# A change to a kernel

A Trainium2 kernel in Tile for eight cores. Each change is traced through the code before it is run; then its result is given, and at the end why.

## The inputs

From the reference program:

~~~python
D_MODEL = 1024
BATCH = 1
SEQ = 1024
DEPTH = 1
HEAD_DIM = 64
N_HEADS_A = 8
N_KV_A = 2
GQA_GROUP = N_HEADS_A // N_KV_A
N_HEADS_B = 8
WIDTH_A = N_HEADS_A * HEAD_DIM
WIDTH_B = N_HEADS_B * HEAD_DIM
KV_WIDTH_A = N_KV_A * HEAD_DIM
IN_WIDTH = WIDTH_A + 2 * KV_WIDTH_A + 3 * WIDTH_B
D_FF = 2816
CONV_WIDTH = 3
GRID_W = 64
ROPE_THETA = 10000.0
ROPE_AXIS_DIM = HEAD_DIM // 2
Q_BLOCK = 128
DIL_BLOCK = 64
DILATED_PATTERNS = ((128, 1), (512, 4), (2048, 16))
NORM_EPS = 1e-6
NEG_INF = -1e30
kernel_name = "hybrid_gqa_axialrope_dilated_alibi_convffn"
_drawn_inputs = setup_float32
def setup_float32(seed: int = 0) -> dict:
    key = jax.random.key(0)
    ks = jax.random.split(key, 16)
    f32 = jnp.float32
    def gain(k, n):
        return 1.0 + 0.05 * jax.random.normal(k, (n,), f32)
    return {
        "x": jax.random.normal(ks[0], (BATCH, SEQ, D_MODEL), f32),
        "norm1_g": gain(ks[1], D_MODEL),
        "w_in": jax.random.normal(ks[2], (D_MODEL, IN_WIDTH), f32) * D_MODEL ** -0.5,
        "qa_norm_g": gain(ks[3], HEAD_DIM),
        "ka_norm_g": gain(ks[4], HEAD_DIM),
        "qb_norm_g": gain(ks[5], HEAD_DIM),
        "kb_norm_g": gain(ks[6], HEAD_DIM),
        "outa_norm_g": gain(ks[7], WIDTH_A),
        "outb_norm_g": gain(ks[8], WIDTH_B),
        "w_out": jax.random.normal(ks[9], (WIDTH_A + WIDTH_B, D_MODEL), f32) * (WIDTH_A + WIDTH_B) ** -0.5,
        "norm2_g": gain(ks[10], D_MODEL),
        "w_up": jax.random.normal(ks[11], (D_MODEL, 2 * D_FF), f32) * D_MODEL ** -0.5,
        "conv_w": jax.random.normal(ks[12], (CONV_WIDTH, 2 * D_FF), f32) * CONV_WIDTH ** -0.5,
        "conv_b": 0.02 * jax.random.normal(ks[13], (2 * D_FF,), f32),
        "w_down": jax.random.normal(ks[14], (D_FF, D_MODEL), f32) * D_FF ** -0.5,
    }
def setup_float32(seed=0):
    import zlib
    import numpy as np
    out = dict(_drawn_inputs(seed))
    spreads = {}
    factors = {'conv_b': 4.717}
    for name, (base, spread) in spreads.items():
        noise = np.random.default_rng([zlib.crc32(name.encode()), seed]).standard_normal(out[name].shape)
        drawn = base * np.exp(spread * noise) if base else spread * noise
        out[name] = __import__('jax').numpy.asarray(drawn.astype(out[name].dtype))
    for name, factor in factors.items():
        out[name] = (out[name] * factor).astype(out[name].dtype)
    return out
def setup_inputs():
    return {k: jnp.asarray(v).astype(jnp.bfloat16) for k, v in setup_float32(0).items()}
~~~

## The kernel

This version passes the check below. Parts that the changes do not touch are left out, as marked.

~~~python
import contextlib
import numpy as np
import concourse.bass as bass
from concourse import mybir
BF = mybir.dt.bfloat16
F32 = mybir.dt.float32
I32 = mybir.dt.int32
A = mybir.AluOpType
AF = mybir.ActivationFunctionType
AX = mybir.AxisListType
ET = mybir.EngineType
EPS = 1e-6
NEG = -1e30
LIMIT = 0x41A00000
GRP = [list(range(8))]
def input_shard_spec():
    return {}
def _bf16(a):
    return np.ascontiguousarray(a.astype(mybir.dt.np(BF)))
def _tables():
    rows = 1024 // 64
    row = np.repeat(np.arange(rows, dtype=np.float32), 64)
    col = np.tile(np.arange(64, dtype=np.float32), rows)
    inv = (np.float32(10000.0) ** (-np.arange(0, 32, 2, dtype=np.float32) / 32)).astype(np.float32)
    ar, ac = row[:, None] * inv[None], col[:, None] * inv[None]
    cr, sr, cc, sc = np.cos(ar), np.sin(ar), np.cos(ac), np.sin(ac)
    C = np.concatenate([cr, cr, cc, cc], 1)
    S = np.concatenate([-sr, sr, -sc, sc], 1)
# ... lines 29 to 42 left out
def kernel(tc, ins, outs):
    nc = tc.nc
    V, S, G, T = nc.vector, nc.scalar, nc.gpsimd, nc.tensor
# ... lines 46 to 51 left out
    def sbp(st, name, side="left", bufs=1):
        return st.enter_context(tc.sbuf_pool(name=name, bufs=bufs, side=side, reuse_waits="tile"))
    def psp(st, name, side="left", bufs=1):
        return st.enter_context(tc.psum_pool(name=name, bufs=bufs, side=side, reuse_waits="tile"))
    with es:
        cst = sbp(es, "cst")
        wts = sbp(es, "wts")
        ident = cst.tile([128, 128], BF, name="ident")
        vecT = cst.tile([128, 4, 44], F32, name="vecT")
        taps = cst.tile([128, 11, 4, 3, 33], BF, name="taps")
        gT = cst.tile([128, 3, 8], F32, name="gT")
        blk = cst.tile([128, 128], BF, name="blk")
        onesD = cst.tile([128, 128], BF, name="onesD")
        epsc = cst.tile([128, 1], F32, name="epsc")
        send = [cst.tile([128, 8, 66 + 2 * h], BF, name=f"send{h}") for h in range(2)]
        recv = [cst.tile([128, 8, 66 + 2 * h], BF, name=f"recv{h}") for h in range(2)]
        xown = [cst.tile([128, 8, 66 + 2 * h], BF, name=f"xown{h}") for h in range(2)]
        wout = wts.tile([128, 8, 1024], BF, name="wout")
        wup = [wts.tile([128, 8, 2, 256], BF, name=f"wup{i}") for i in range(11)]
# ... lines 71 to 74 left out
        p1 = sbp(eb, "p1")
        wk = sbp(eb, "wk", bufs=2)
        vec = att.tile([44, 4, 128], BF, name="vec")
        vg = att.tile([8, 3, 128], BF, name="vg")
        gq = p1.tile([128, 4, 64], BF, name="gq")
        gr = p1.tile([1, 4, 64], BF, name="gr")
        x_sb = p1.tile([128, 8, 1024], BF, name="x_sb")
        w_sb = p1.tile([128, 8, 6, 64], BF, name="w_sb")
        tab = p1.tile([128, 2, 8, 64], BF, name="tab")
        xT = p1.tile([128, 8, 1028], BF, name="xT")
        ropeC = p1.tile([128, 8, 2, 64], BF, name="ropeC")
        ropeS = p1.tile([128, 8, 2, 64], BF, name="ropeS")
        gsw = p1.tile([128, 2, 64], BF, name="gsw")
        ebt = att.tile([128, 640], BF, name="ebt")
        bias = att.tile([128, 640], BF, name="bias")
        def loadx(t0, n=1):
            nc.sync.dma_start(
                out=x_sb[:, t0 : t0 + n, :],
                in_=ins["x"][0, 128 * t0 : 128 * (t0 + n), :].rearrange("(t p) d -> p t d", p=128),
            )
        loadx(0)
        loadx(1)
        S.dma_start(out=ident[:], in_=d_id[:])
        S.dma_start(out=vg[0:8, 0, :], in_=ins["norm1_g"].rearrange("(j p) -> j p", p=128))
        for n, g in enumerate(["qa_norm_g", "qb_norm_g", "ka_norm_g", "kb_norm_g"]):
            G.dma_start(out=gr[:, n, :], in_=ins[g][:].rearrange("(o d) -> o d", o=1))
        S.preload_act_table_set("natural_log_exp_and_others")
        pid = nc.sync.partition_id()
        pidv = nc.vector.partition_id()
        wi = ins["w_in"]
        wqb = wi[:, 768:2304].rearrange("(k p) (i c) -> p k i c", p=128, i=3)
        wkv = wi[:, 512:768].rearrange("(k p) (i c) -> p k i c", p=128, i=2)
        wqa = wi[:, 0:512].rearrange("(k p) c -> p k c", p=128)
        for kk in range(2):
            ks = slice(4 * kk, 4 * kk + 4)
            nc.sync.dma_start(out=w_sb[:, ks, 0, :], in_=wqa[:, ks, bass.ds(pid * 64, 64)])
            for i in range(3):
                nc.sync.dma_start(out=w_sb[:, ks, 1 + 2 * i, :], in_=wqb[:, ks, i, bass.ds(pid * 64, 64)])
            for i in range(2):
                nc.sync.dma_start(out=w_sb[:, ks, 2 + 2 * i, :], in_=wkv[:, ks, i, bass.ds((pid // 4) * 64, 64)])
        nc.sync.dma_start(out=tab[:], in_=d_cs[:])
        for t in range(2, 8):
            loadx(t)
        nc.sync.dma_start(out=ebt[:], in_=d_exp[bass.ds(pid, 1), :, :].rearrange("o p f -> (o p) f"))
        nc.sync.dma_start(out=bias[:], in_=d_bias[bass.ds(pid, 1), :, :].rearrange("o p f -> (o p) f"))
        wo = ins["w_out"].rearrange("(two r p) n -> two p r n", two=2, p=64)
        for r in range(8):
            for two in range(2):
# ... lines 123 to 132 left out
        V.memset(blk[64:128, 64:128], 1.0 / 512)
        V.memset(onesD[:], 1.0 / 1024)
        V.memset(epsc[:], EPS)
        ec = contextlib.ExitStack()
        with ea:
            cc = ec.enter_context(tc.collective(replica_groups=GRP, shared_outs=[recv[0][:], recv[1][:]], sems=2))
            qTA = att.tile([128, 1024], BF, name="qTA")
            kTA = att.tile([128, 1024], BF, name="kTA")
            qTB = att.tile([128, 1024], BF, name="qTB")
            kTB = att.tile([128, 1024], BF, name="kTB")
            vv = att.tile([128, 8, 4, 64], BF, name="vv")
            vB4 = att.tile([128, 8, 128], BF, name="vB4")
            msx = p1.tile([128, 8], F32, name="msx")
            cab = att.tile([128, 2], F32, name="cab")
            cmx = att.tile([128, 1], F32, name="cmx")
            gab = p1.tile([128, 4, 64], F32, name="gab")
            gmx = p1.tile([128, 4], F32, name="gmx")
            gB = p1.tile([128, 64], BF, name="gB")
            gBT = att.tile([128, 1], F32, name="gBT")
# ... lines 152 to 159 left out
            G.dma_start(out=vec[0:44, 0:3, :], in_=ins["conv_w"].rearrange("w (j p) -> j w p", p=128))
            G.dma_start(out=vec[0:44, 3, :], in_=ins["conv_b"].rearrange("(j p) -> j p", p=128))
            for h in range(2):
                G.memset(send[h][:], 0.0)
            G.memset(vv[:, :, 1:3, :], 1.0)
            G.memset(vB4[:, :, 0:64], 1.0)
            G.memset(xT[:, :, 0:2], 0.0)
            G.memset(xT[:, :, 1026:1028], 0.0)
            man = lambda *e: tc.manual_schedule(engines=set(e))
            two = psp(es, "two", bufs=2)
            big = psp(ea, "big", "right", 2)
            po = psp(ea, "po", "right", 1)
            def bank():
                return two.tile([128, 512], F32, name="pt", tag="pt")
            def bankb():
                return two.tile([128, 8, 128], BF, name="ptb", tag="pt")
            def pair():
                return big.tile([128, 2, 512], F32, name="ps", tag="ps")
            def small(src, rows, n):
                ps = bankb()
                for s in range(n):
                    T.transpose(ps[:, s, 0:rows], src[0:rows, s, :], ident[0:rows, 0:rows])
                return ps[:, 0:n, 0:rows]
            def warm(n):
                ps = bank()
                for _ in range(n):
                    T.matmul(ps[:], ident[:], x_sb[:, 0, 0:512], start=True, stop=True)
            kr = kTB[:].rearrange("d (m r) -> d r m", r=4)
            qr = qTB[:].rearrange("d (m r) -> d r m", r=4)
            WIN = [
                [(1, 0, 0), (2, 0, 256), (0, 1, 0), (3, 1, 192), (4, 1, 384)],
                [(5, 0, 0), (6, 0, 256), (7, 1, 0), (4, 1, 192), (3, 1, 384)],
            ]
            mx = att.tile([128, 24], F32, name="mx")
            mxb = att.tile([128, 24], BF, name="mxb")
            rc = att.tile([128, 2, 512], F32, name="rc")
            rcb = [rc[:, i, :].bitcast(BF).rearrange("p (a b) -> p a b", a=2) for i in range(2)]
            rb = rc[0:1].rearrange("p a b -> p (a b)")
            def span(h, t):
                lo, hi = max(128 * t - 64, 512 * h, 0), min(128 * t + 192, 512 * h + 512)
                return lo, hi, lo - 128 * t + 64
            class Attention:
                def __init__(self, h, slow, o=None):
                    self.h, self.slow, self.o, self.P = h, slow, o or [None, None], {}
                    self.nB = 0
                    self.steps = [("a", 0), ("a", 1), ("a", 2), ("b1", 0), ("b2", 0), ("a", 3)]
                    if h:
                        self.steps = [("b1", 0), ("b2", 0), ("a", 0), ("a", 1), ("a", 2), ("a", 3)]
                def scores(self, n, weigh=True):
                    kind, i = self.steps[n]
                    h, slow, q0 = self.h, self.slow, 512 * self.h
                    ps = pair()
                    if slow:
                        P = rcb[n % 2]
                    else:
                        P = pap.tile([128, 2, 512], BF, name="P", tag="P")
                    self.P[n] = P
                    f = lambda ap: ap.rearrange("p a b -> p (a b)")
                    if kind == "a":
                        for u in range(2):
                            t = 2 * i + u
                            T.matmul(ps[:, u, :], kTA[:, 128 * t : 128 * t + 128], qTA[:, q0 : q0 + 512], start=True, stop=True)
                        S.activation(P[:], ps[:], AF.Exp)
                    elif kind == "b1":
                        for t, bk, off in WIN[h]:
                            lo, hi, e0 = span(h, t)
                            o = ps[:, bk, off : off + hi - lo]
                            T.matmul(o, kTB[:, 128 * t : 128 * t + 128], qTB[:, lo:hi], start=True, stop=not slow)
                            if slow:
                                T.matmul(o, ident[:], bias[:, e0 : e0 + hi - lo], start=False, stop=True)
                        S.activation(f(P[:])[:, 0:960], f(ps[:])[:, 0:960], AF.Exp)
                    else:
                        e0 = 256 + 128 * (1 - h)
                        for r in range(4):
                            for a in range(2):
                                o = ps[:, r // 2, 256 * (r % 2) + 128 * a : 256 * (r % 2) + 128 * a + 128]
                                T.matmul(
                                    o, kr[:, r, 128 * a : 128 * a + 128], qr[:, r, 128 * h : 128 * h + 128], start=True, stop=not slow
                                )
                                if slow:
                                    T.matmul(o, ident[:], bias[:, e0 + 128 * a : e0 + 128 * a + 128], start=False, stop=True)
                        S.activation(P[:], ps[:], AF.Exp)
                    if weigh:
                        self.weigh(n)
                def weigh(self, n):
# ... lines 245 to 247 left out
                    P = self.P[n]
# ... lines 249 to 263 left out
                def to_b(self, out, lhsT, rhs):
                    self.nB += 1
                    T.matmul(out, lhsT, rhs, start=(self.nB == 1), stop=(self.nB == 13), skip_group_check=True)
                def values(self, n):
                    kind, i = self.steps[n]
                    w = 0 if kind == "a" else 1
                    if self.o[w] is None:
                        self.o[w] = po.tile([128, 512], F32, name=f"o{w}", tag=f"o{w}")
                    oA, oB = self.o
                    h, q0, P = self.h, 512 * self.h, self.P.pop(n)
                    f = lambda ap: ap.rearrange("p a d -> p (a d)")
                    if kind == "a":
                        for u in range(2):
                            t = 2 * i + u
                            T.matmul(oA[:], f(vv[:, t, 0:2, :]), P[:, u, :], start=(t == 0), stop=(t == 7))
                    elif kind == "b1":
                        for t, bk, off in WIN[h]:
                            lo, hi, _e = span(h, t)
                            self.to_b(oB[:, lo - q0 : hi - q0], f(vv[:, t, 2:4, :]), P[:, bk, off : off + hi - lo])
                    else:
                        ov = oB[:].rearrange("p (m r) -> p r m", r=4)
                        for r in range(4):
                            for a in range(2):
                                c = 256 * (r % 2) + 128 * a
                                self.to_b(ov[:, r, :], vB4[:, 2 * r + a, :], P[:, r // 2, c : c + 128])
# ... lines 289 to 292 left out
                            self.values(n - 2)
                    self.values(4)
                    self.values(5)
            psP, qns, psTs, chain = {}, {}, {}, {}
            def turn(t):
                psT = psTs[t] = bankb()
                for k in range(8):
                    T.transpose(psT[:, k, :], x_sb[:, t, 128 * k : 128 * k + 128], ident[:])
            def evac(t):
                V.tensor_copy(xT[:, :, 2 + 128 * t : 130 + 128 * t], psTs.pop(t)[:])
            def sqx(t):
                scr = wk.tile([128, 1024], BF, name="scr")
                S.activation(scr[:], x_sb[:, t, :], AF.Square, accum_out=msx[:, t : t + 1])
            def project(t, k0=0, k1=8):
                if t % 2 == 0 and k0 == 0:
                    psP[t // 2] = pair()
                for k in range(k0, k1):
                    T.matmul(
                        psP[t // 2][:, t % 2, 0:384],
                        xT[:, k, 2 + 128 * t : 130 + 128 * t],
                        w_sb[:, k].rearrange("p i c -> p (i c)"),
                        start=(k == 0),
                        stop=(k == 7),
                    )
            def norms1(tp):
                t0 = 2 * tp
                ps = psP[tp]
                mm = wk.tile([128, 2, 5], F32, name="mm")
                e2 = wk.tile([128, 2], F32, name="e2")
                m4 = wk.tile([128, 2, 4], F32, name="m4")
                sq = wk.tile([128, 2, 256], BF, name="sq")
                r5 = wk.tile([128, 2, 5], F32, name="r5")
                S.activation(sq[:], ps[:, :, 0:256], AF.Square)
                V.tensor_scalar(mm[:, :, 4], msx[:, t0 : t0 + 2], 1.0 / 1024, EPS, A.mult, A.add)
                V.tensor_scalar(e2[:], msx[:, t0 : t0 + 2], EPS / 1024, EPS * EPS, A.mult, A.add)
                V.tensor_reduce(m4[:], sq[:].rearrange("p t (h d) -> p t h d", d=64), AX.X, A.add)
                V.scalar_tensor_tensor(
                    mm[:, :, 0:4], m4[:], 1.0 / 64, e2[:].unsqueeze(2).to_broadcast([128, 2, 4]), A.mult, A.add
                )
                chain[tp] = (mm, r5)
            def norms2(tp):
                mm, r5 = chain[tp]
                S.activation(mm[:], mm[:], AF.Ln)
                S.activation(r5[:], mm[:], AF.Exp, scale=-0.5)
            def norms3(tp):
                t0 = 2 * tp
                qn = qns[tp] = wk.tile([128, 2, 2, 2, 64], BF, name="qn")
                V.tensor_tensor(
                    qn[:].rearrange("p u n a d -> p u (n a) d"),
                    psP[tp][:, :, 0:256].rearrange("p u (h d) -> p u h d", d=64),
                    chain[tp][1][:, :, 0:4].unsqueeze(3).to_broadcast([128, 2, 4, 64]),
                    A.mult,
                )
                t1 = wk.tile([128, 4, 64], BF, name="t1")
                qa = qn[:, :, :, 0, :].rearrange("p u n d -> p (u n) d")
                (V if tp == 3 else G).tensor_tensor(t1[:], qa, ropeC[:, t0 : t0 + 2].rearrange("p u n d -> p (u n) d"), A.mult)
                chain[tp] += (t1, qa)
            def norms4(tp):
                t0 = 2 * tp
                mm, r5, t1, qa = chain[tp]
                V.tensor_tensor(
                    vv[:, t0 : t0 + 2, 0:4:3, :],
                    psP[tp][:, :, 256:384].rearrange("p u (h d) -> p u h d", d=64),
                    r5[:, :, 4:5].unsqueeze(3).to_broadcast([128, 2, 2, 64]),
                    A.mult,
                )
                t2 = wk.tile([128, 4, 64], BF, name="t2")
                hv = lambda ap: ap.rearrange("p u (b h i) -> p u b h i", b=2, h=2)
                for h in range(2):
                    V.tensor_tensor(
                        hv(t2[:])[:, :, :, h, :],
                        hv(qa)[:, :, :, 1 - h, :],
                        hv(ropeS[:, t0 : t0 + 2].rearrange("p u n d -> p (u n) d"))[:, :, :, h, :],
                        A.mult,
                    )
                V.tensor_tensor(qa, t1[:], t2[:], A.add)
            def turnq(tp):
                qn = qns[tp]
                psq = po.tile([128, 512], F32, name=f"o{tp % 2}", tag=f"o{tp % 2}")[:, 0:256].bitcast(BF)
                psq = psTs["q", tp] = psq.rearrange("p (n u c) -> p n u c", n=2, u=2)
                for u in range(2):
                    for n in range(2):
                        T.transpose(psq[:, n, u, :], qn[:, u, n].rearrange("p a d -> p (a d)"), ident[:])
            def evacq(tp):
                psq = psTs.pop(("q", tp))
                cs = slice(256 * tp, 256 * tp + 256)
                V.tensor_copy(qTA[0:64, cs], psq[0:64, 0].rearrange("p t c -> p (t c)"))
                V.tensor_copy(kTA[0:64, cs], psq[0:64, 1].rearrange("p t c -> p (t c)"))
                S.copy(qTB[0:64, cs], psq[64:128, 0].rearrange("p t c -> p (t c)"))
                S.mul(kTB[0:64, cs], psq[64:128, 1].rearrange("p t c -> p (t c)"), gBT[64:128, 0:1])
# ... lines 383 to 390 left out
            def evacv(a):
                V.tensor_copy(vB4[:].rearrange("p (r a) d -> p a r d", a=2)[:, a, :, 64:128], psTs.pop(("v", a)))
            def scale_w(E, k):
                w = w_sb[:, k].rearrange("p i c -> p (i c)")
                if E is S:
                    S.mul(w, w, gT[:, 0, k : k + 1])
                else:
                    E.tensor_scalar(w, w, gT[:, 0, k : k + 1], None, A.mult)
            with man(ET.PE, ET.Activation, ET.DVE):
                V.tensor_copy(gT[:, 0:1, :], small(vg[:, 0:1, :], 8, 1))
                sqx(0)
                turn(0)
                evac(0)
                pg = bank()
                T.matmul(pg[:, 0:256], onesD[0:1, :], gr[:].rearrange("o n d -> o (n d)"), start=True, stop=True)
                pgv = pg[:, 0:256].rearrange("p (n d) -> p n d", d=64)
                V.tensor_scalar(gq[:, 0:2, :], pgv[:, 0:2, :], 128.0, None, A.mult)
                V.tensor_scalar(gq[:, 2:4, :], pgv[:, 2:4, :], 1024.0, None, A.mult)
                turn(1)
                warm(5)
                evac(1)
                sqx(1)
                V.tensor_tensor(gB[:], gq[:, 1, :], gq[:, 3, :], A.mult)
                for k in range(4):
                    scale_w(V, k)
                project(0, 0, 4)
                V.scalar_tensor_tensor(gab[:], gq[:], -1.0, gq[:], A.mult, A.max)
                V.tensor_reduce(gmx[:], gab[:], AX.X, A.max)
                V.scalar_tensor_tensor(cab[:], gmx[:, 0:2], 64 * 1.02, gmx[:, 2:4], A.mult, A.mult)
                V.tensor_reduce(cmx[:], cab[:], AX.X, A.max)
                V.tensor_scalar(cab[:], cab[:], -1.0, None, A.mult)
                ps = bankb()
                T.transpose(ps[0:64, 0, :], gB[:], ident[:])
                V.tensor_copy(gBT[64:128, :], ps[0:64, 0, 0:1])
                gv = gq[:].rearrange("p (n two) d -> p n two d", two=2)[:, :, 0, :]
                sw = lambda ap: ap.rearrange("p n (b h i) -> p (n b) h i", b=2, h=2)
                for k in range(4, 8):
                    scale_w(V if k % 2 else S, k)
                project(0, 4, 8)
                for h in range(2):
                    V.tensor_copy(
                        sw(gsw[:])[:, :, h, :],
                        gq[:].rearrange("p (n two) (b h i) -> p n two b h i", two=2, b=2, h=2)[:, :, 0, :, 1 - h, :],
                    )
                for n in range(2):
                    G.tensor_tensor(ropeC[:, :, n, :], tab[:, 0], gv[:, n : n + 1, :].to_broadcast([128, 8, 64]), A.mult)
                turn(2)
                evac(2)
                project(1)
                for n in range(2):
                    V.tensor_tensor(ropeS[:, :, n, :], tab[:, 1], gsw[:, n : n + 1, :].to_broadcast([128, 8, 64]), A.mult)
                att0 = Attention(0, False)
                sqx(2)
                for p in range(1, 4):
                    turn(2 * p + 1)
                    evac(2 * p + 1)
                    norms1(p - 1)
                    sqx(2 * p + 1)
                    project(2 * p)
                    if p > 1:
                        turnq(p - 2)
                    if p < 3:
                        turn(2 * p + 2)
                    norms2(p - 1)
                    if p > 1:
                        evacq(p - 2)
                    norms3(p - 1)
                    if p < 3:
                        evac(2 * p + 2)
                        sqx(2 * p + 2)
                    norms4(p - 1)
                    if p == 1:
                        for kT, qT, i in ((kTA, qTA, 0), (kTB, qTB, 1)):
                            V.tensor_scalar(qT[64:65, :], kT[64:65, :], cab[64:65, i : i + 1], None, A.mult)
                    project(2 * p + 1)
                norms1(3)
                att0.scores(0)
                norms2(3)
                turnq(2)
                evacq(2)
                norms3(3)
                att0.scores(1)
                norms4(3)
# ... lines 474 to 483 left out
                att0.scores(4)
                att0.values(1)
                att0.values(2)
                att0.scores(5)
                for h in range(2):
                    V.tensor_copy(xown[h][:], xT[:, :, bass.ds(pidv * 64 + 512 * h, 66 + 2 * h)])
                creg = nc.values_load(
                    cmx[0:1, 0:1].bitcast(I32),
                    engines=[ET.PE, ET.Activation, ET.DVE],
# ... lines 493 to 496 left out
            wdn = ffl.tile([128, 22, 1024], BF, name="wdn")
# ... lines 498 to 501 left out
            NT = [64, 66]
            NW = [66, 68]
            x1 = [ffl.tile([128, 8, 66 + 2 * h], BF, name=f"x1{h}") for h in range(2)]
            hT = [ffl.tile([128, 8, 66 + 2 * h], BF, name=f"hT{h}") for h in range(2)]
            sq1 = ffl.tile([128, 8, 68], BF, name="sq1")
            xg = ffl.tile([128, 8, 68], BF, name="xg")
            mixn = ffl.tile([128, 8, 68], BF, name="mixn")
            rr = [ffl.tile([128, 68], BF, name=f"rr{i}") for i in range(2)]
            rf = ffl.tile([128, 68], F32, name="rf")
            def rstd(h, ps, out):
                W = NW[h]
                S.activation(rf[:, 0:W], ps[:, 0:W], AF.Ln, bias=epsc[:])
                S.activation(out[:, 0:W], rf[:, 0:W], AF.Exp, scale=-0.5)
            def gain(k):
                return lambda n: gT[:, k, :].unsqueeze(2).to_broadcast([128, 8, n])
            def tail1(h):
                W = NW[h]
                rv = recv[h][:, :, 0:W]
                E = G if h else V
                V.tensor_tensor(sq1[:, :, 0:W], rv, rv, A.mult)
                E.tensor_tensor(xg[:, :, 0:W], rv, gain(2)(W), A.mult)
                ps = bank()
                for k in range(8):
                    T.matmul(ps[:, 0:W], blk[:], sq1[:, k, 0:W], start=(k == 0), stop=(k == 7))
                rstd(h, ps, rr[0])
                V.tensor_tensor(mixn[:, :, 0:W], xg[:, :, 0:W], rr[0][:, 0:W].unsqueeze(1).to_broadcast([128, 8, W]), A.mult)
            def tail2(h, m0):
                W = NW[h]
                px = bank()
                pv = px[:, 0 : 4 * W].rearrange("p (m w) -> p m w", m=4)
                for i in range(4):
                    m = m0 + i
                    for k in range(8):
                        T.matmul(pv[:, i, :], wout[:, k, 128 * m : 128 * m + 128], mixn[:, k, 0:W], start=(k == 0), stop=(k == 7))
                V.tensor_tensor(x1[h][:, m0 : m0 + 4, 0:W], pv, xown[h][:, m0 : m0 + 4, 0:W], A.add)
                xv = x1[h][:, m0 : m0 + 4, 0:W]
                V.tensor_tensor(sq1[:, m0 : m0 + 4, 0:W], xv, xv, A.mult)
                (G if h else V).tensor_tensor(
                    xg[:, m0 : m0 + 4, 0:W], xv, gT[:, 1, m0 : m0 + 4].unsqueeze(2).to_broadcast([128, 4, W]), A.mult
                )
            def tail3(h):
                W = NW[h]
                ps = bank()
                for k in range(8):
                    T.matmul(ps[:, 0:W], onesD[:], sq1[:, k, 0:W], start=(k == 0), stop=(k == 7))
                rstd(h, ps, rr[1])
                V.tensor_tensor(hT[h][:, :, 0:W], xg[:, :, 0:W], rr[1][:, 0:W].unsqueeze(1).to_broadcast([128, 8, W]), A.mult)
# ... lines 549 to 601 left out
            def halo(h):
                s = send[h]
                V.tensor_copy(s[:, 1:8, 0:2], s[:, 0:7, 64:66])
                if h:
                    V.tensor_copy(s[:, 0, 0:2], send[0][:, 7, 64:66])
                    V.tensor_copy(s[:, 0:7, 66:68], s[:, 1:8, 2:4])
            def exchange(h):
                inc = cc.remote_dma_broadcast_einops(
                    recv[h][:], send[h][:], remote_sem=cc.sems[h], rearrange="R p S f -> S p R f"
                )
                cc.wait_inc(cc.sems[h], inc, acquire=[recv[h][:]])
            at = Attention(1, False)
            with man(ET.PE, ET.Activation, ET.DVE):
                at.scores(0)
                att0.values(3)
                att0.values(4)
                att0.values(5)
                with tc.If(creg > LIMIT, preferred_fallthrough_block=False):
# ... lines 620 to 661 left out
        act = [ffr.tile([128, 22, 64 + 2 * h], BF, name=f"act{h}") for h in range(2)]
        yT = ffr.tile([128, 8, 66], BF, name="yT")
        osb = [ffr.tile([66, 1024], BF, name=f"osb{h}") for h in range(2)]
# ... lines 665 to 668 left out
        def add2():
            if half:
                h, i, c, m = half.pop()
                b = 22 + 2 * i
                if (i < 9) if h == 0 else (i in (7, 8)):
                    V.tensor_tensor(c[:], c[:], m[:, :, 2, :], A.add)
                    G.tensor_tensor(
                        c[:, 2:4], c[:, 2:4], vecT[:, 3, b : b + 2].unsqueeze(2).to_broadcast([128, 2, NT[h]]), A.add
                    )
                else:
# ... lines 679 to 683 left out
        def up(h, i):
            W, n = NW[h], NT[h]
            ps = pu.tile([128, 512], F32, name="pu", tag="pu")
# ... lines 687 to 699 left out
            u = fw.tile([128, 4, W], BF, name="u", tag="u")
# ... lines 701 to 704 left out
            m = fw.tile([128, 4, 3, n], BF, name="m", tag="m")
# ... lines 706 to 715 left out
            c = fc.tile([128, 4, n], BF, name="c", tag="c")
# ... lines 717 to 719 left out
        def glu(h, i):
            n = NT[h]
            c = held.pop((h, i))
            ge = fg.tile([128, 2, n], BF, name="ge", tag="ge")
            for j in range(2):
                b = 2 * i + j
                S.activation(ge[:, j], c[:, j], AF.Gelu_apprx_tanh, bias=vecT[:, 3, b : b + 1])
            G.tensor_tensor(act[h][:, 2 * i : 2 * i + 2, :], c[:, 2:4], ge[:], A.mult)
        d0 = pd.tile([128, 8, 64], F32, name="d0")
        d1 = [pd.tile([128, 512], F32, name=f"d1{i}") for i in range(2)]
        dv = [[d0[:, m, :] for m in range(8)], [d1[m // 4][:, 66 * (m % 4) : 66 * (m % 4) + 66] for m in range(8)]]
        def down(h, j, m0=0, m1=8):
            for m in range(m0, m1):
                first = j == 0 and (m == 0 or (h == 1 and m == 4))
                T.matmul(
                    dv[h][m], wdn[:, j, 128 * m : 128 * m + 128], act[h][:, j, :], start=first, stop=(j == 21), skip_group_check=True
                )
        def rows(h, m0, m1):
            n = NT[h]
            src = d0[:, m0:m1, :] if h == 0 else d1[m0 // 4][:, 0:264].rearrange("p (m w) -> p m w", m=4)[:, m0 % 4 : (m1 - 1) % 4 + 1]
            V.tensor_tensor(yT[:, m0:m1, 0:n], src, x1[h][:, m0:m1, 1 : 1 + n], A.add)
        def cols(h, m0, m1):
            n = NT[h]
            ps = bankb()
            w = 128 * (m1 - m0)
            for m in range(m0, m1):
                T.transpose(ps[0:n, m - m0, :], yT[:, m, 0:n], ident[:])
            dst, src = osb[h][0:n, 128 * m0 : 128 * m1], ps[0:n].rearrange("p m c -> p (m c)")[:, 0:w]
            if m0:
                V.tensor_copy(dst, src)
            else:
                S.copy(dst, src)
        M = (ET.PE, ET.Activation, ET.DVE, ET.Pool)
        out = outs[0][0]
        pend = []
        def step(h, i, glus):
            up(h, i)
            for _ in range(glus):
                if pend:
                    glu(*pend.pop(0))
            pend.append((h, i))
        with man(*M):
            for i in range(11):
                step(0, i, 0 if i < 8 else 2)
                if i == 3:
                    tail1(1)
                if i in (5, 6):
                    tail2(1, 4 * (i - 5))
                if i == 7:
                    tail3(1)
            for i in range(3):
                step(1, i, 2)
                if i:
                    for j in range(4 * i - 4, 4 * i):
# ... lines 774 to 776 left out
        with tc.collective(replica_groups=GRP, shared_outs=[all0] + all1, sems=4) as c2, man(*M):
            def gather(dst, src, i):
                inc = c2.remote_dma_broadcast_einops(dst, src, remote_sem=c2.sems[i], repeat="R p f -> S p R f")
                c2.wait_inc(c2.sems[i], inc, acquire=[dst])
            for i in range(3, 11):
                if i == 7:
                    rows(0, 0, 4)
                    rows(0, 4, 8)
                step(1, i, 2)
                for j in range(4 * i - 4, min(4 * i, 22)):
                    down(0, j)
                if i == 7:
                    cols(0, 0, 4)
                    cols(0, 4, 8)
                    gather(all0, osb[0][0:64, :], 0)
                    nc.sync.dma_start(out=out[63:511, :].rearrange("(r p) d -> p r d", p=64), in_=all0[:, 1:8, :])
                    nc.sync.dma_start(out=out[0:63, :], in_=all0[1:64, 0, :])
            add2()
            while pend:
                glu(*pend.pop(0))
            def finish(c, m0, m1):
                cols(1, m0, m1)
                cs = slice(128 * m0, 128 * m1)
                dst = all1[c][:, :, 0 : 128 * (m1 - m0)]
                gather(dst, osb[1][0:66, cs], 1 + c)
                nc.sync.dma_start(out=out[512:1024, cs].rearrange("(r p) d -> p r d", p=64), in_=dst[1:65])
                nc.sync.dma_start(out=out[511:512, cs], in_=dst[0:1, 0, :])
            for m0, m1 in ((0, 4), (4, 8)):
                for j in range(18):
                    down(1, j, m0, m1)
            for j in range(18, 22):
                down(1, j, 0, 4)
            rows(1, 0, 4)
            for j in range(18, 22):
                down(1, j, 4, 6)
            rows(1, 4, 6)
            for j in range(18, 22):
# ... lines 814 to 819 left out
~~~

## The check

Each version is built for the chip and then run in the instruction-level simulator with its race detector on. The run must end, and the outputs must be finite and agree with the reference within bounds. A version can fail by a data race, a semaphore race, a deadlock, NaN or inf, wrong values, a read of memory that it has not written, or a refusal by the build. The simulator fills memory that was never written with NaN and refuses most reads of bytes that still belong to an earlier tile. Tile gives a tile its slot at its first write; tiles of one tag take their slots in the order in which the code first writes them, while other ready work may be reordered; a deadlock over slots is found when the kernel is built. The race detector takes semaphore waits and drains, with what follows from them, as order. Queue order serves between TensorE's matmuls and transposes, except in the row-tile case below; on another engine it does not order a compute instruction's write after an earlier compute instruction's read, whatever the distance. It also counts as data races, when nothing orders them, two engines on one PSUM bank and 32-partition quadrant, reads included; two matmuls from different row tiles of one tiling mode into one bank and quadrant; and two Pool instructions in which different Q7 cores both read or both write the same 16 partitions, the cores being counted from each operand's start partition. A wait on an engine's compute instruction covers its earlier compute instructions. Most reads of SBUF or PSUM bytes last written under another tensor's name are refused, padding included.

## Change 1, to the kernel above

~~~diff
--- before.py
+++ after.py
@@ -78,42 +78,42 @@
         vg = att.tile([8, 3, 128], BF, name="vg")
         gq = p1.tile([128, 4, 64], BF, name="gq")
         gr = p1.tile([1, 4, 64], BF, name="gr")
-        x_sb = p1.tile([128, 8, 1024], BF, name="x_sb")
         w_sb = p1.tile([128, 8, 6, 64], BF, name="w_sb")
         tab = p1.tile([128, 2, 8, 64], BF, name="tab")
-        xT = p1.tile([128, 8, 1028], BF, name="xT")
+        xT = p1.tile([128, 8, 1056], BF, name="xT")
         ropeC = p1.tile([128, 8, 2, 64], BF, name="ropeC")
         ropeS = p1.tile([128, 8, 2, 64], BF, name="ropeS")
         gsw = p1.tile([128, 2, 64], BF, name="gsw")
         ebt = att.tile([128, 640], BF, name="ebt")
         bias = att.tile([128, 640], BF, name="bias")
-        def loadx(t0, n=1):
-            nc.sync.dma_start(
-                out=x_sb[:, t0 : t0 + n, :],
-                in_=ins["x"][0, 128 * t0 : 128 * (t0 + n), :].rearrange("(t p) d -> p t d", p=128),
+        def loadx(t):
+            nc.sync.dma_start_transpose(
+                out=xT[:, :, 16 + 128 * t : 144 + 128 * t], in_=ins["x"][0, 128 * t : 128 * t + 128, :]
             )
         loadx(0)
-        loadx(1)
         S.dma_start(out=ident[:], in_=d_id[:])
         S.dma_start(out=vg[0:8, 0, :], in_=ins["norm1_g"].rearrange("(j p) -> j p", p=128))
         for n, g in enumerate(["qa_norm_g", "qb_norm_g", "ka_norm_g", "kb_norm_g"]):
             G.dma_start(out=gr[:, n, :], in_=ins[g][:].rearrange("(o d) -> o d", o=1))
-        S.preload_act_table_set("natural_log_exp_and_others")
         pid = nc.sync.partition_id()
+        pida = nc.scalar.partition_id()
         pidv = nc.vector.partition_id()
         wi = ins["w_in"]
         wqb = wi[:, 768:2304].rearrange("(k p) (i c) -> p k i c", p=128, i=3)
         wkv = wi[:, 512:768].rearrange("(k p) (i c) -> p k i c", p=128, i=2)
         wqa = wi[:, 0:512].rearrange("(k p) c -> p k c", p=128)
-        for kk in range(2):
+        for kk, (q, r) in enumerate(((S, pida), (nc.sync, pid))):
             ks = slice(4 * kk, 4 * kk + 4)
-            nc.sync.dma_start(out=w_sb[:, ks, 0, :], in_=wqa[:, ks, bass.ds(pid * 64, 64)])
+            q.dma_start(out=w_sb[:, ks, 0, :], in_=wqa[:, ks, bass.ds(r * 64, 64)])
             for i in range(3):
-                nc.sync.dma_start(out=w_sb[:, ks, 1 + 2 * i, :], in_=wqb[:, ks, i, bass.ds(pid * 64, 64)])
+                q.dma_start(out=w_sb[:, ks, 1 + 2 * i, :], in_=wqb[:, ks, i, bass.ds(r * 64, 64)])
             for i in range(2):
-                nc.sync.dma_start(out=w_sb[:, ks, 2 + 2 * i, :], in_=wkv[:, ks, i, bass.ds((pid // 4) * 64, 64)])
+                q.dma_start(out=w_sb[:, ks, 2 + 2 * i, :], in_=wkv[:, ks, i, bass.ds((r // 4) * 64, 64)])
+        S.preload_act_table_set("natural_log_exp_and_others")
+        loadx(1)
+        loadx(2)
         nc.sync.dma_start(out=tab[:], in_=d_cs[:])
-        for t in range(2, 8):
+        for t in range(3, 8):
             loadx(t)
         nc.sync.dma_start(out=ebt[:], in_=d_exp[bass.ds(pid, 1), :, :].rearrange("o p f -> (o p) f"))
         nc.sync.dma_start(out=bias[:], in_=d_bias[bass.ds(pid, 1), :, :].rearrange("o p f -> (o p) f"))
@@ -135,14 +135,12 @@
         V.memset(epsc[:], EPS)
         ec = contextlib.ExitStack()
         with ea:
-            cc = ec.enter_context(tc.collective(replica_groups=GRP, shared_outs=[recv[0][:], recv[1][:]], sems=2))
             qTA = att.tile([128, 1024], BF, name="qTA")
             kTA = att.tile([128, 1024], BF, name="kTA")
             qTB = att.tile([128, 1024], BF, name="qTB")
             kTB = att.tile([128, 1024], BF, name="kTB")
             vv = att.tile([128, 8, 4, 64], BF, name="vv")
             vB4 = att.tile([128, 8, 128], BF, name="vB4")
-            msx = p1.tile([128, 8], F32, name="msx")
             cab = att.tile([128, 2], F32, name="cab")
             cmx = att.tile([128, 1], F32, name="cmx")
             gab = p1.tile([128, 4, 64], F32, name="gab")
@@ -163,8 +161,8 @@
                 G.memset(send[h][:], 0.0)
             G.memset(vv[:, :, 1:3, :], 1.0)
             G.memset(vB4[:, :, 0:64], 1.0)
-            G.memset(xT[:, :, 0:2], 0.0)
-            G.memset(xT[:, :, 1026:1028], 0.0)
+            G.memset(xT[:, :, 14:16], 0.0)
+            G.memset(xT[:, :, 1040:1042], 0.0)
             man = lambda *e: tc.manual_schedule(engines=set(e))
             two = psp(es, "two", bufs=2)
             big = psp(ea, "big", "right", 2)
@@ -183,7 +181,7 @@
             def warm(n):
                 ps = bank()
                 for _ in range(n):
-                    T.matmul(ps[:], ident[:], x_sb[:, 0, 0:512], start=True, stop=True)
+                    T.matmul(ps[:, 0:128], ident[:], ident[:], start=True, stop=True)
             kr = kTB[:].rearrange("d (m r) -> d r m", r=4)
             qr = qTB[:].rearrange("d (m r) -> d r m", r=4)
             WIN = [
@@ -205,10 +203,10 @@
                     self.steps = [("a", 0), ("a", 1), ("a", 2), ("b1", 0), ("b2", 0), ("a", 3)]
                     if h:
                         self.steps = [("b1", 0), ("b2", 0), ("a", 0), ("a", 1), ("a", 2), ("a", 3)]
-                def scores(self, n, weigh=True):
+                def scores(self, n, weigh=True, split=False):
                     kind, i = self.steps[n]
                     h, slow, q0 = self.h, self.slow, 512 * self.h
-                    ps = pair()
+                    ps = None if split else pair()
                     if slow:
                         P = rcb[n % 2]
                     else:
@@ -218,8 +216,12 @@
                     if kind == "a":
                         for u in range(2):
                             t = 2 * i + u
-                            T.matmul(ps[:, u, :], kTA[:, 128 * t : 128 * t + 128], qTA[:, q0 : q0 + 512], start=True, stop=True)
-                        S.activation(P[:], ps[:], AF.Exp)
+                            o = bank() if split else ps[:, u, :]
+                            T.matmul(o[:], kTA[:, 128 * t : 128 * t + 128], qTA[:, q0 : q0 + 512], start=True, stop=True)
+                            if split:
+                                S.activation(P[:, u, :], o[:], AF.Exp)
+                        if not split:
+                            S.activation(P[:], ps[:], AF.Exp)
                     elif kind == "b1":
                         for t, bk, off in WIN[h]:
                             lo, hi, e0 = span(h, t)
@@ -293,29 +295,34 @@
                             self.values(n - 2)
                     self.values(4)
                     self.values(5)
-            psP, qns, psTs, chain = {}, {}, {}, {}
-            def turn(t):
-                psT = psTs[t] = bankb()
-                for k in range(8):
-                    T.transpose(psT[:, k, :], x_sb[:, t, 128 * k : 128 * k + 128], ident[:])
-            def evac(t):
-                V.tensor_copy(xT[:, :, 2 + 128 * t : 130 + 128 * t], psTs.pop(t)[:])
-            def sqx(t):
-                scr = wk.tile([128, 1024], BF, name="scr")
-                S.activation(scr[:], x_sb[:, t, :], AF.Square, accum_out=msx[:, t : t + 1])
+            psP, qns, psTs, chain, sxs = {}, {}, {}, {}, {}
+            def squares(t):
+                sx = sxs[t] = wk.tile([128, 8, 128], BF, name="sx")
+                xt = xT[:, :, 16 + 128 * t : 144 + 128 * t]
+                if t % 2 or t == 0:
+                    S.activation(sx[:], xt, AF.Square)
+                else:
+                    V.tensor_tensor(sx[:], xt, xt, A.mult)
             def project(t, k0=0, k1=8):
                 if t % 2 == 0 and k0 == 0:
                     psP[t // 2] = pair()
+                ps = psP[t // 2]
                 for k in range(k0, k1):
                     T.matmul(
-                        psP[t // 2][:, t % 2, 0:384],
-                        xT[:, k, 2 + 128 * t : 130 + 128 * t],
+                        ps[:, t % 2, 0:384],
+                        xT[:, k, 16 + 128 * t : 144 + 128 * t],
                         w_sb[:, k].rearrange("p i c -> p (i c)"),
                         start=(k == 0),
                         stop=(k == 7),
+                        skip_group_check=True,
                     )
+                if k1 == 8:
+                    sx = sxs.pop(t)
+                    for k in range(8):
+                        T.matmul(
+                            ps[:, t % 2, 384:385], sx[:, k], onesD[:, 0:1], start=False, stop=(k == 7), skip_group_check=True
+                        )
             def norms1(tp):
-                t0 = 2 * tp
                 ps = psP[tp]
                 mm = wk.tile([128, 2, 5], F32, name="mm")
                 e2 = wk.tile([128, 2], F32, name="e2")
@@ -323,8 +330,8 @@
                 sq = wk.tile([128, 2, 256], BF, name="sq")
                 r5 = wk.tile([128, 2, 5], F32, name="r5")
                 S.activation(sq[:], ps[:, :, 0:256], AF.Square)
-                V.tensor_scalar(mm[:, :, 4], msx[:, t0 : t0 + 2], 1.0 / 1024, EPS, A.mult, A.add)
-                V.tensor_scalar(e2[:], msx[:, t0 : t0 + 2], EPS / 1024, EPS * EPS, A.mult, A.add)
+                V.tensor_scalar(mm[:, :, 4], ps[:, :, 384], EPS, None, A.add)
+                V.tensor_scalar(e2[:], ps[:, :, 384], EPS, EPS * EPS, A.mult, A.add)
                 V.tensor_reduce(m4[:], sq[:].rearrange("p t (h d) -> p t h d", d=64), AX.X, A.add)
                 V.scalar_tensor_tensor(
                     mm[:, :, 0:4], m4[:], 1.0 / 64, e2[:].unsqueeze(2).to_broadcast([128, 2, 4]), A.mult, A.add
@@ -345,7 +352,7 @@
                 )
                 t1 = wk.tile([128, 4, 64], BF, name="t1")
                 qa = qn[:, :, :, 0, :].rearrange("p u n d -> p (u n) d")
-                (V if tp == 3 else G).tensor_tensor(t1[:], qa, ropeC[:, t0 : t0 + 2].rearrange("p u n d -> p (u n) d"), A.mult)
+                V.tensor_tensor(t1[:], qa, ropeC[:, t0 : t0 + 2].rearrange("p u n d -> p (u n) d"), A.mult)
                 chain[tp] += (t1, qa)
             def norms4(tp):
                 t0 = 2 * tp
@@ -398,73 +405,62 @@
                     E.tensor_scalar(w, w, gT[:, 0, k : k + 1], None, A.mult)
             with man(ET.PE, ET.Activation, ET.DVE):
                 V.tensor_copy(gT[:, 0:1, :], small(vg[:, 0:1, :], 8, 1))
-                sqx(0)
-                turn(0)
-                evac(0)
                 pg = bank()
                 T.matmul(pg[:, 0:256], onesD[0:1, :], gr[:].rearrange("o n d -> o (n d)"), start=True, stop=True)
                 pgv = pg[:, 0:256].rearrange("p (n d) -> p n d", d=64)
                 V.tensor_scalar(gq[:, 0:2, :], pgv[:, 0:2, :], 128.0, None, A.mult)
                 V.tensor_scalar(gq[:, 2:4, :], pgv[:, 2:4, :], 1024.0, None, A.mult)
-                turn(1)
-                warm(5)
-                evac(1)
-                sqx(1)
                 V.tensor_tensor(gB[:], gq[:, 1, :], gq[:, 3, :], A.mult)
-                for k in range(4):
-                    scale_w(V, k)
-                project(0, 0, 4)
+                ps = bankb()
+                T.transpose(ps[0:64, 0, :], gB[:], ident[:])
+                V.tensor_copy(gBT[64:128, :], ps[0:64, 0, 0:1])
+                warm(30)
+                squares(0)
+                gv = gq[:].rearrange("p (n two) d -> p n two d", two=2)[:, :, 0, :]
+                sw = lambda ap: ap.rearrange("p n (b h i) -> p (n b) h i", b=2, h=2)
+                for h in range(2):
+                    V.tensor_copy(
+                        sw(gsw[:])[:, :, h, :],
+                        gq[:].rearrange("p (n two) (b h i) -> p n two b h i", two=2, b=2, h=2)[:, :, 0, :, 1 - h, :],
+                    )
                 V.scalar_tensor_tensor(gab[:], gq[:], -1.0, gq[:], A.mult, A.max)
                 V.tensor_reduce(gmx[:], gab[:], AX.X, A.max)
                 V.scalar_tensor_tensor(cab[:], gmx[:, 0:2], 64 * 1.02, gmx[:, 2:4], A.mult, A.mult)
                 V.tensor_reduce(cmx[:], cab[:], AX.X, A.max)
                 V.tensor_scalar(cab[:], cab[:], -1.0, None, A.mult)
-                ps = bankb()
-                T.transpose(ps[0:64, 0, :], gB[:], ident[:])
-                V.tensor_copy(gBT[64:128, :], ps[0:64, 0, 0:1])
-                gv = gq[:].rearrange("p (n two) d -> p n two d", two=2)[:, :, 0, :]
-                sw = lambda ap: ap.rearrange("p n (b h i) -> p (n b) h i", b=2, h=2)
+                for k in range(4):
+                    scale_w(V, k)
+                project(0, 0, 4)
                 for k in range(4, 8):
                     scale_w(V if k % 2 else S, k)
                 project(0, 4, 8)
-                for h in range(2):
-                    V.tensor_copy(
-                        sw(gsw[:])[:, :, h, :],
-                        gq[:].rearrange("p (n two) (b h i) -> p n two b h i", two=2, b=2, h=2)[:, :, 0, :, 1 - h, :],
-                    )
+                squares(1)
                 for n in range(2):
                     G.tensor_tensor(ropeC[:, :, n, :], tab[:, 0], gv[:, n : n + 1, :].to_broadcast([128, 8, 64]), A.mult)
-                turn(2)
-                evac(2)
+                squares(2)
                 project(1)
+                for kT, qT, i in ((kTA, qTA, 0), (kTB, qTB, 1)):
+                    V.tensor_scalar(qT[64:65, :], kT[64:65, :], cab[64:65, i : i + 1], None, A.mult)
                 for n in range(2):
                     V.tensor_tensor(ropeS[:, :, n, :], tab[:, 1], gsw[:, n : n + 1, :].to_broadcast([128, 8, 64]), A.mult)
                 att0 = Attention(0, False)
-                sqx(2)
                 for p in range(1, 4):
-                    turn(2 * p + 1)
-                    evac(2 * p + 1)
                     norms1(p - 1)
-                    sqx(2 * p + 1)
+                    squares(2 * p + 1)
                     project(2 * p)
-                    if p > 1:
-                        turnq(p - 2)
+                    if p == 3:
+                        att0.scores(0, split=True)
+                    norms2(p - 1)
+                    norms3(p - 1)
+                    norms4(p - 1)
                     if p < 3:
-                        turn(2 * p + 2)
-                    norms2(p - 1)
-                    if p > 1:
-                        evacq(p - 2)
-                    norms3(p - 1)
+                        squares(2 * p + 2)
+                    project(2 * p + 1)
                     if p < 3:
-                        evac(2 * p + 2)
-                        sqx(2 * p + 2)
-                    norms4(p - 1)
-                    if p == 1:
-                        for kT, qT, i in ((kTA, qTA, 0), (kTB, qTB, 1)):
-                            V.tensor_scalar(qT[64:65, :], kT[64:65, :], cab[64:65, i : i + 1], None, A.mult)
-                    project(2 * p + 1)
+                        turnq(p - 1)
+                        evacq(p - 1)
                 norms1(3)
-                att0.scores(0)
+                att0.scores(1)
                 norms2(3)
                 turnq(2)
                 evacq(2)
@@ -486,7 +482,7 @@
                 att0.values(2)
                 att0.scores(5)
                 for h in range(2):
-                    V.tensor_copy(xown[h][:], xT[:, :, bass.ds(pidv * 64 + 512 * h, 66 + 2 * h)])
+                    V.tensor_copy(xown[h][:], xT[:, :, bass.ds(pidv * 64 + 512 * h + 14, 66 + 2 * h)])
                 creg = nc.values_load(
                     cmx[0:1, 0:1].bitcast(I32),
                     engines=[ET.PE, ET.Activation, ET.DVE],
@@ -610,6 +606,7 @@
                     recv[h][:], send[h][:], remote_sem=cc.sems[h], rearrange="R p S f -> S p R f"
                 )
                 cc.wait_inc(cc.sems[h], inc, acquire=[recv[h][:]])
+            cc = ec.enter_context(tc.collective(replica_groups=GRP, shared_outs=[recv[0][:], recv[1][:]], sems=2))
             at = Attention(1, False)
             with man(ET.PE, ET.Activation, ET.DVE):
                 at.scores(0)
@@ -670,7 +667,7 @@
             if half:
                 h, i, c, m = half.pop()
                 b = 22 + 2 * i
-                if (i < 9) if h == 0 else (i in (7, 8)):
+                if (i < 10) if h == 0 else (i in (7, 8)):
                     V.tensor_tensor(c[:], c[:], m[:, :, 2, :], A.add)
                     G.tensor_tensor(
                         c[:, 2:4], c[:, 2:4], vecT[:, 3, b : b + 2].unsqueeze(2).to_broadcast([128, 2, NT[h]]), A.add
@@ -752,20 +749,20 @@
         M = (ET.PE, ET.Activation, ET.DVE, ET.Pool)
         out = outs[0][0]
         pend = []
-        def step(h, i, glus):
+        def step(h, i, glus, keep=0):
             up(h, i)
             for _ in range(glus):
-                if pend:
+                if len(pend) > keep:
                     glu(*pend.pop(0))
             pend.append((h, i))
         with man(*M):
             for i in range(11):
-                step(0, i, 0 if i < 8 else 2)
-                if i == 3:
+                step(0, i, 0 if i < 9 else 2)
+                if i == 4:
                     tail1(1)
-                if i in (5, 6):
-                    tail2(1, 4 * (i - 5))
-                if i == 7:
+                if i in (6, 7):
+                    tail2(1, 4 * (i - 6))
+                if i == 8:
                     tail3(1)
             for i in range(3):
                 step(1, i, 2)
@@ -782,9 +779,11 @@
                 if i == 7:
                     rows(0, 0, 4)
                     rows(0, 4, 8)
-                step(1, i, 2)
+                step(1, i, 2, int(i > 6))
                 for j in range(4 * i - 4, min(4 * i, 22)):
                     down(0, j)
+                for j in range(4 * max(i - 7, 0), 4 * max(i - 6, 0)):
+                    down(1, j, 0, 4)
                 if i == 7:
                     cols(0, 0, 4)
                     cols(0, 4, 8)
@@ -801,10 +800,9 @@
                 gather(dst, osb[1][0:66, cs], 1 + c)
                 nc.sync.dma_start(out=out[512:1024, cs].rearrange("(r p) d -> p r d", p=64), in_=dst[1:65])
                 nc.sync.dma_start(out=out[511:512, cs], in_=dst[0:1, 0, :])
-            for m0, m1 in ((0, 4), (4, 8)):
-                for j in range(18):
-                    down(1, j, m0, m1)
-            for j in range(18, 22):
+            for j in range(18):
+                down(1, j, 4, 8)
+            for j in range(16, 22):
                 down(1, j, 0, 4)
             rows(1, 0, 4)
             for j in range(18, 22):
~~~

### Trace

1. Hunks in order.
 - `x_sb` removed. `xT` grows to `[128, 8, 1056]` and is filled by `dma_start_transpose` on SP at columns 16+128t.
 - `w_sb` halves are loaded from ACT and SP, with `pida` a second partition id. The table preload moves.
 - The `cc` collective is entered later. `msx` removed. xT pad memsets move to 14:16 and 1040:1042. `warm` uses `ident`.
 - `scores` gains `split` (two `pt` banks instead of one `ps` pair).
 - `squares` (tag `sx`) replaces `turn`/`evac`/`sqx`. `project` adds column 384 by matmul, and `norms1` reads it. `t1` goes all on VectorE.
 - The prologue and `p` loop are reordered. The `xown` offset gains 14.
 - `add2` threshold 9→10, `step` gains `keep`, tails shift one step, and `down(1, j, 0, 4)` is interleaved.

2. Transposing DMA. Is the form legal? The Trainium skill's DMA page asks for HWDGE, an SBUF destination, 2-byte dtype, partitions in 16s and 32-byte alignment. The queue is `nc.sync`, the dtype bf16 and the partitions 128. Column 16 is byte 32, each t adds 256 bytes, and a k row is 1056·2 = 2112 = 66·32. All aligned. The input is 128 tokens × 1024, giving `xT[p, k, t]` = x[t, 128k+p], which matches the old `turn`.

3. Two transpose streams, or a transpose beside remote writes? All eight transposes issue from SP, so there is one stream. Remote sends start in `exchange`, whose `cc` is now entered after the att0 code. Tile serializes transposes against remote sends. The name `cc` is bound late in the closure: `exchange` is defined just before `cc = ec.enter_context(...)` and called after it. No printed line uses `cc` sooner.

4. Who writes xT before each read? DMA covers 16..1039 and memsets cover 14,15 and 1040,1041. `xown` starts at `pidv*64 + 512*h + 14`: the minimum is 14, and the maximum is 448+512+14 = 974, ending at 1042. Old column 2 was token 0 and it is now 16, a shift of 14. Columns 0:14 and 1042:1056 are never read in printed lines. Bounds and values agree.

5. Column 384. Does the sum start from stale PSUM? `project` k=0 has `start=True` on `ps[:, t % 2, 0:384]`. The skill's PSUM page says that clears the written bits of the whole 2 KiB bank on all quadrants written. `t % 2` picks bank 0 or 1 of the pair. The first `start=False` matmul on column 384 finds the bit clear and overwrites; the next seven add. No other start touches that bank between. For t=0, k 0..3 then 4..7 are split but only k=0 starts. `sx[:, k]` is [128 features, 128 tokens] and `onesD[:, 0:1]` is 1/1024, so the result is the mean square. `mm` = mean+EPS and `e2` = EPS·mean+EPS², equal to the old formulas.

6. In `norms1`, ScalarE reads columns 0:256 while VectorE reads 384 of the same banks. Is that a bank conflict? Both are reads of one tensor by two engines, and Tile orders any same-bank pair of two engines within a tensor. Each VectorE instruction has one PSUM input.

7. `sx` slots (2). squares(0)→s0, project(0) reads it; squares(1)→s1; squares(2)→s0 after project(0); project(1). At p=1: squares(3)→s1, project(2), squares(4)→s0, project(3). At p=3: squares(7)→s1 after project(5), project(6) reads s0, project(7) reads s1. Every reuse follows the previous reader in written order, so no cycle.

8. `ps` pairs (2). psP[0], psP[1]; psP[2] at p=2 takes psP[0]'s slot, last read by norms4(0) in p=1. psP[3] at p=3 follows norms4(1) in p=2. `scores(1)` then takes psP[2]'s slot, and norms4(2) is earlier in p=3. Clear.

9. `pt` slots: small→0, pg→1, gBT transpose→0 after the gT copy, warm→1 after the gq reads. VectorE does gT, gq, gq, gB, gBT copy in that order, so PE is never asked for something behind its own wait. The split scores take slots 0 and 1. `o[:]` works for a tile or an AP, and `P[:, u, :]` is written for both u.

10. Is data ready for `scores(0, split=True)` at p=3? It reads kTA 0:256 and qTA 0:512. evacq(0) ends p=1 and evacq(1) ends p=2, covering 0:512. Row 64 of qTA is written before the p loop, after `cab`. The rest of `kTA`'s rows are set in left-out lines. turnq order over `o0`, `o1` is unchanged. qn slots: norms3(2) at p=3 reuses qn0, read by turnq(0) in p=1; norms3(3) reuses qn1, read by turnq(1) in p=2.

11. Removed blocks. `sqx`'s wait on x_sb and `evac`'s copy disappear with their buffers; projects now wait on the DMA writing xT. Weight loads by ACT and SP touch different k halves, each with its own engine's register. `gBT` is written earlier than any evacq. Space shrinks by x_sb's 16 KiB against 448 bytes of growth, and `sx` matches `scr` at 2 KiB.

12. `pend` by hand. h=0: nine entries after i=8; i=9 pops 0,1 →8; i=10 pops 2,3 →7. h=1: i=0 pops 4,5; i=1: 6,7; i=2: 8,9; i=3 pops (0,10),(1,0); i=4: (1,1),(1,2); i=5: (1,3),(1,4); i=6: (1,5); i=7 keeps one, no pop; i=8: (1,6); i=9: (1,7); i=10: (1,8). down(0, 20..21) at i=6 needs (0,10), popped at i=3. down(1) j 0..3 at i=7 needs (1,0),(1,1); j 4..7 at i=8 needs (1,3); j 8..11 at i=9 needs (1,5); j 12..15 at i=10 needs (1,7). All popped earlier or in that same step before the downs.

13. Coverage after the loop: m 4..7 gets j 0..17, then m 0..3 gets 16..21, then 18..21 for m 4,5. m 0..3 had 0..15, so 22 terms once each. Starts fall only on j=0 with m=0 or m=4, one per `d1` bank, and m=0 is the first issued in its bank. The left-out tail must finish m 6,7, and its lines are not altered.

14. Live `c` tiles: the peak before the first glu rises from nine (at i=8) to ten (at i=9). Does `fc` hold ten? Its buffer count is left out. If it is short, the write of c(9) waits for glu(0,0), issued behind it; whether that cycles depends on unseen lines of `up`. No verdict can rest there. tail3(1) at i=8 still precedes step(1,0), and the `add2` branch at i=9 uses the printed form used at i=8.

15. Weighing: nothing printed fails. The riskiest new access is column 384 accumulated without its own start, closed by `start=(k == 0)` clearing the whole bank. The `fc` depth stays as residual doubt, with deadlock its likely form. The forecast is a pass.

Verdict before the run: it passes the check (chance of passing: 80 in 100).

### Result

The version passed the check.

## Why change 1 passed

A near version read memory that it had not written, or went out of bounds:

~~~text
concourse.bass_interp.WorkerFailure: Worker process crashed during simulation: 1 (exit code 1)
Worker 1 raised RuntimeError: Attempt to read data for sbuf tensor xT_143 (id: 37) accessed memory that's partially uninitialized
~~~

From that version to this one:

~~~diff
--- before.py
+++ after.py
@@ -483,5 +483,5 @@
                 att0.scores(5)
                 for h in range(2):
-                    V.tensor_copy(xown[h][:], xT[:, :, bass.ds(pidv * 64 + 512 * h, 66 + 2 * h)])
+                    V.tensor_copy(xown[h][:], xT[:, :, bass.ds(pidv * 64 + 512 * h + 14, 66 + 2 * h)])
                 creg = nc.values_load(
                     cmx[0:1, 0:1].bitcast(I32),
~~~

The easiest place to break is the padded front of `xT`. The transposing DMAs write columns 16 to 1039, and the memsets write 14:16 and 1040:1042. Columns 0:14 and 1042:1056 get no printed write.

Every reader must therefore move by the same 14 columns, from token 0 at column 2 to token 0 at column 16. `project` and `squares` do so with `16 + 128 * t`, and the `xown` copy with `pidv * 64 + 512 * h + 14`. That copy starts at 14 at the lowest and ends at 974 + 68 = 1042 at the highest, exactly the written span.

In the near version the copy lacks `+ 14`. With `pidv` 0 and `h` 0 it reads columns 0:66, of which 0:14 were never written. The message names `xT` as "partially uninitialized", and this copy is the only line that differs between the two versions, so it is the reader. The message names worker 1, but nothing printed maps workers to `pidv`. A core with `pidv` 1 would start at 64 and read only written columns, though 14 tokens too early.

The deciding rule comes from the stated check and the message: a copy's read of SBUF bytes never written is refused. On a chip the unshifted copy would also give wrong tokens on every core (not run).

The trace in hindsight. The forecast was right. Step 4 decided it: minimum start 14, maximum start 974, end 1042, all inside written columns; the near run failed on that offset alone.

Step 3 is false in "now entered after the att0 code": `att0.values(3)`, `att0.values(4)` and `att0.values(5)` still follow `cc = ec.enter_context(...)`. Its conclusion stands, since `exchange` is called only after `cc` exists. Step 8 counts one `scores(1)`, but the diff leaves the old `att0.scores(1)` after `norms3(3)` in place, so that step is scored twice; the second takes the first's slot, while `norms4(3)`, the last reader of psP[3], is still to be written, as in the kernel before, and the pass shows that no cycle follows.

The pass settles step 14's doubt about the `fc` depth, which rested on left-out lines: no deadlock arose at ten held tiles. Steps 10 and 13 also leaned on left-out lines, for the other rows of `kTA` and the tail of `down`.

To carry over. When a tile's padding or token offset moves, recompute the lowest and highest column of every reader, register-held slices included, and compare them with the union of the columns that the DMAs and memsets write.
